# A change to a kernel

A Trainium2 kernel in raw Bass. Each change is traced through the code before it is run; then its result is given, and at the end why.

## The inputs

From the reference program:

~~~python
D_MODEL = 1024
BATCH = 1
SEQ = 512
DEPTH = 1
SSM_WIDTH = 512
SSM_GROUP = 16
SSM_GROUPS = SSM_WIDTH // SSM_GROUP
SSM_STATE = 64
DT_MIN = 0.001
DT_MAX = 0.1
N_HEADS = 8
N_KV_HEADS = 2
HEAD_DIM = 64
Q_PER_KV = N_HEADS // N_KV_HEADS
ATTN_WIDTH = N_HEADS * HEAD_DIM
KV_WIDTH = N_KV_HEADS * HEAD_DIM
WINDOW = 128
BLOCK = 128
SPLITS = (SSM_WIDTH,
          SSM_WIDTH + ATTN_WIDTH,
          SSM_WIDTH + ATTN_WIDTH + KV_WIDTH,
          SSM_WIDTH + ATTN_WIDTH + 2 * KV_WIDTH,
          SSM_WIDTH + ATTN_WIDTH + 2 * KV_WIDTH + D_MODEL)
IN_COLS = SSM_WIDTH + ATTN_WIDTH + 2 * KV_WIDTH + 2 * D_MODEL
N_GROUPS = 4
EXPERTS_PER_GROUP = 4
N_EXPERTS = N_GROUPS * EXPERTS_PER_GROUP
TOP_K = 2
D_EXPERT = 256
EPS = 1e-6
NEG = -1e30
kernel_name = "hybrid_s5_swa_sink_hmoe"
~~~

The reference program's inputs, by name, type and shape:

~~~text
x: float32 [1, 512, 1024]
norm_mix: float32 [1, 1024]
w_in: float32 [1, 1024, 3328]
ssm_lam_re: float32 [1, 32, 64]
ssm_lam_im: float32 [1, 32, 64]
ssm_log_dt: float32 [1, 32]
ssm_b_re: float32 [1, 32, 64, 16]
ssm_b_im: float32 [1, 32, 64, 16]
ssm_c_re: float32 [1, 32, 16, 64]
ssm_c_im: float32 [1, 32, 16, 64]
ssm_d: float32 [1, 512]
w_ssm_glu_val: float32 [1, 512, 1024]
w_ssm_glu_gate: float32 [1, 512, 1024]
q_norm: float32 [1, 64]
k_norm: float32 [1, 64]
attn_sinks: float32 [1, 8]
w_attn_up: float32 [1, 512, 1024]
w_out: float32 [1, 1024, 1024]
norm_ffn: float32 [1, 1024]
w_coarse: float32 [1, 1024, 4]
w_fine: float32 [1, 1024, 16]
w_expert_up: float32 [1, 16, 1024, 512]
w_expert_down: float32 [1, 16, 256, 1024]
~~~

## The kernel

This version passes the check below. Parts that the changes do not touch are left out, as marked.

~~~python
import math
from contextlib import ExitStack
import concourse.bass as bass
from concourse import mybir
F32 = mybir.dt.float32
F32R = mybir.dt.float32r
I32 = mybir.dt.int32
U32 = mybir.dt.uint32
ALU = mybir.AluOpType
ACT = mybir.ActivationFunctionType
AX_X = mybir.AxisListType.X
P = 128
# ... lines 13 to 16 left out
HIDE = 1e30
GELU_IN = math.sqrt(2.0 / math.pi)
GELU_CUBE = 0.044715
def hybrid_layer(nc, x, norm_mix, w_in, lam_re, lam_im, log_dt, b_re, b_im, c_re, c_im, d_skip,
                 w_glu_val, w_glu_gate, q_norm, k_norm, sinks, w_attn_up, w_out, norm_ffn,
                 w_coarse, w_fine, w_up, w_down, out):
    SEQ, D = x.shape[1], x.shape[2]
# ... lines 24 to 27 left out
    GROUPS, STATE = lam_re.shape[1], lam_re.shape[2]
# ... lines 29 to 33 left out
    TCH = 2 * GCH
    HEADS, HD = sinks.shape[1], q_norm.shape[1]
    KVH = 2
    QPK = HEADS // KVH
# ... lines 38 to 47 left out
    NQ = TT * KVH
# ... lines 49 to 52 left out
    with ExitStack() as ctx:
        def sb(name, shape, dt=F32):
            return ctx.enter_context(nc.sbuf_tensor(name, shape, dt))
        def sem(name):
            return ctx.enter_context(nc.semaphore(name))
        SLOT = DC * 512
# ... lines 59 to 61 left out
        sizes = dict(raw=2 * PIECE, pair=4 * PIECE, ht=2 * SLOT, uz=CT_ * 512, qy=4 * 512, gs=SLOT, ga=SLOT, u4=ST * CH,
                     att=3 * 1024, v=TT * KW, kt=KVH * SEQ, rot=4 * SPC * CH // 2, ssm=max(SSM_FLOATS, 4 * DOWN + 6 * 256))
# ... lines 64 to 66 left out
        arenas = [sb("arena_front", [P, n_front]), sb("arena_back", [P, sum(sizes.values()) - n_front])]
# ... lines 68 to 71 left out
        def part(name, start, size, /, **dims):
            o = at[name] + start
            v = arenas[0][:, o:o + size] if name in front else arenas[1][:, o - n_front:o - n_front + size]
            if dims:
                v = v.rearrange("row (%s) -> row %s" % (" ".join(dims), " ".join(dims)),
                                **{k: d for k, d in list(dims.items())[1:]})
            return v
        def rounded(name, where, start, shape):
            return nc.alloc_sbuf_tensor_at(name, shape, F32R, offset=arena_at + 4 * (at[where] + start))
        raw = [part("raw", s * PIECE, PIECE) for s in range(2)]
        places = [("pair", 0), ("pair", 2 * PIECE), ("ht", 0), ("ht", 2 * PIECE)]
        split = rounded("split", "pair", 0, [P, 2, 2, 2, PIECE])
        q_split = rounded("q_split", "gs", 0, [P, 2, 2, PIECE])
# ... lines 85 to 87 left out
        h_high = rounded("h_high", "ht", 0, [P, DC, SEQ])
        h_low = rounded("h_low", "ht", SLOT, [P, DC, SEQ])
        m_high = rounded("m_high", "gs", 0, [P, DC, SEQ])
        m_low = rounded("m_low", "ga", 0, [P, DC, SEQ])
        down = [part("ssm", s * DOWN, DOWN, k=2, n=D) for s in range(2)]
        up_high = [rounded(f"up_high{s}", "gs", s * SLOT, [P, SLOT]) for s in range(2)]
        down_high = [rounded(f"down_high{s}", "ssm", (2 + s) * DOWN, [P, DOWN]) for s in range(2)]
        down_low = [rounded(f"down_low{s}", "ssm", s * DOWN, [P, DOWN]) for s in range(2)]
        x_in = part("gs", 0, SLOT, t=TT, d=D)
        xn = part("ga", 0, SLOT, t=TT, d=D)
        mix_gain = part("qy", 0, D)
        ffn_gain = part("kt", 0, D)
        x2 = part("uz", 0, SLOT, t=TT, d=D)
        ts_gate = part("gs", 0, SLOT, m=DC, t=SEQ)
        ta_gate = part("ga", 0, SLOT, m=DC, t=SEQ)
        uT = part("uz", 0, CT_ * 512, c=CT_, j=SUB, n=CH)
        zT = part("uz", 0, CT_ * 512, c=CT_, t=SEQ)
        qT = part("qy", 0, 4 * 512, h=4, t=SEQ)
        u4 = part("u4", 0, ST * CH, s=ST, n=CH)
        qk_raw = [part("att", 512 * i, 512, h=HEADS, d=HD) for i in range(2)]
        qk_sq = [part("att", 1024 + 512 * i, 512, h=HEADS, d=HD) for i in range(2)]
        qk_nrm = [part("att", 2048 + 512 * i, 512, h=HEADS, d=HD) for i in range(2)]
        v_tok = part("v", 0, TT * KW, t=TT, n=KW)
        kT = part("kt", 0, KVH * SEQ, g=KVH, t=SEQ)
        probs = [part("att", 1024 * i, 1024, h=QPK, k=2 * P) for i in range(2)]
        pT = part("att", 2048, 1024, f=2, h=QPK, q=P)
        def R(i):
            return part("att", i * P, P)[0:ST, :]
# ... lines 116 to 121 left out
        def spart(name, start=0, size=None, /, **dims):
            return part("ssm", ssm[name][0] + start, size or ssm[name][1], **dims)
# ... lines 124 to 133 left out
        xg = [part("raw", D * i, D) for i in range(2)]
        xgT = [part("raw", 2 * D + D * i, D, k=DC, n=P) for i in range(2)]
        xt_high = [rounded("xt_high0", "raw", 2 * D, [P, DC, P]), rounded("xt_high1", "u4", 0, [P, DC, P])]
        xt_low = [rounded("xt_low0", "raw", 3 * D, [P, DC, P]), rounded("xt_low1", "u4", D, [P, DC, P])]
        h2 = [part("u4", D * i, D) for i in range(2)]
        y_out = [part("att", 1280 + D * i, D) for i in range(2)]
        at_high = [rounded(f"at_high{i}", "att", 1280 + 2 * D + 512 * i, [P, 2, P]) for i in range(2)]
        at_low = [rounded(f"at_low{i}", "att", 1280 + 2 * D + 512 * i + 256, [P, 2, P]) for i in range(2)]
        actT = part("att", 1280 + 2 * D, 256, k=2, n=P)
        th_e = [part("ssm", 4 * DOWN + 256 * i, 256) for i in range(2)]
        a1_e = [part("ssm", 4 * DOWN + 512 + 256 * i, 256) for i in range(2)]
        act_e = [part("ssm", 4 * DOWN + 1024 + 256 * i, 256) for i in range(2)]
        pick = [rounded(f"pick{i}", "rot", 512 * i, [P, TT, CAP])[:] for i in range(2)]
        gath = [part("pair", D * i, D) for i in range(2 * TT)]
        ident = sb("ident", [P, P])
# ... lines 149 to 155 stand in the diff
        par_i = sb("par_i", [P, 1], I32)
        par = sb("par", [P, 3])
        half_col = sb("half_col", [P, 16])
        halfpi = sb("halfpi", [P, 1])
        d_col = sb("d_col", [P, CT_])
        qg = sb("qg", [P, 3])
        sink = sb("sink", [P, HEADS])
        ssq = sb("ssq", [P, 2 * TT])
        rstd = sb("rstd", [P, 2 * TT])
        qss = sb("qss", [P, 2 * TT, HEADS])
        qrs = sb("qrs", [P, 2 * TT, HEADS])
        ldt = sb("ldt", [ST, 2, 2])
        prm = sb("prm", [P, 7, ST])
        b_raw = spart("Sre", 0, 512, f=2, s=ST, h=GCH)
        c_raw = spart("Sim", 0, 512, f=2, c=CT_, p=STATE)
        c_exp = part("ga", 0, 1024, f=2, c=CT_, g=2, p=STATE)
        pw = sb("pw", [P, 2, SUB + 1, ST])
        pw_down = sb("pw_down", [P, 2, SUB - 1, ST])
        e1 = sb("e1", [P, 2, 3, ST])
        sc_t = sb("sc_t", [P, 6, ST])
        et = part("rot", 0, 4 * SPC * CH // 2, f=4, s=SPC, n=CH // 2)
        weight_tmp = sb("weight_tmp", [P, SPC, SUB * TCH])
        smx = sb("smx", [P, 2, 6, QPK])
        rw = sb("rw", [P, DC, NG + NE])
        rt = part("att", 0, 12 * TT * NE, f=12, t=TT, e=NE)
        lg = part("att", 768, TT * (NG + NE), t=TT, n=NG + NE)
        rs_ = sb("rs_", [P, 16, TT])
        tg = rounded("tg", "att", 1024, [P, NE, TT, 4])
        pos = sb("pos", [P, NE, TT])
        cnt = sb("cnt", [P, NE])
        flag_f = sb("flag_f", [P, 1])
        flag = sb("flag", [1, 1], I32)
        idx_all = sb("idx_all", [P, NE], U32)
        gate_all = sb("gate_all", [P, NE])
        idx = sb("idx", [P, 2], U32)
        gate = sb("gate", [P, 1])
        dest = sb("dest", [P, 2, TT], U32)
# ... lines 193 to 196 left out
        sc = [bank("sc0"), bank("sc1")]
        mb = [bank("m0"), bank("m1")]
        const_ready = sem("const_ready")
# ... lines 200 to 209 left out
        down_loaded = [sem(f"down_loaded{s}") for s in range(2)]
        sq_done = sem("sq_done")
        var_done = sem("var_done")
        rstd_done = sem("rstd_done")
        xn_done = sem("xn_done")
        pj_full, tp_full = sem("pj_full"), sem("tp_full")
        pj_free = [sem("pj_free0"), sem("pj_free1")]
        tp_free = [sem("tp_free0"), sem("tp_free1")]
        uT_done, u4_loaded = sem("uT_done"), sem("u4_loaded")
# ... lines 219 to 225 stand in the diff
        rows_done, cexp_done, bbd_done = (sem(n) for n in ("rows_done", "cexp_done", "bbd_done"))
        rot_done = sem("rot_done")
        e_done = sem("e_done")
        w1_done, w1T_done, cl_done, toep_done = (sem(n) for n in ("w1_done", "w1T_done", "cl_done", "toep_done"))
        bu_full, bu_read, S_done = sem("bu_full"), sem("bu_read"), sem("S_done")
        y_full, y_evac, z_full, yv_done = (sem(n) for n in ("y_full", "y_evac", "z_full", "yv_done"))
        z_sq, z_arg, z_th, z_done = (sem(n) for n in ("z_sq", "z_arg", "z_th", "z_done"))
        mg_full, mg_act, mg_free, merged_done = (sem(n) for n in ("mg_full", "mg_act", "mg_free", "merged_done"))
        x2_done = sem("x2_done")
# ... lines 235 to 253 left out
        pj_order, tp_order = [], []
        for t in range(TT):
            tp_order += [("h", t, f) for f in range(2)]
        pj_order += [("u", c) for c in range(CT_)]
        tp_order += [("prm",), ("ct", 0), ("ct", 1)]
        for j in range(2 * TT):
            pj_order += [("qkv", j)]
            if j >= 2:
                tp_order += [("qkt", j - 2)]
        tp_order += [("qkt", j) for j in range(2 * TT - 2, 2 * TT)]
        for i in range(2 * DC + 1):
            if i < 2 * DC:
                pj_order += [("gate", i)]
            if i % 4 == 0 and i < 2 * DC:
                tp_order += [("w", i // 4, 0), ("w", i // 4, 1)]
            if i % 4 == 2:
                tp_order += [("k", i // 4)]
            if i % 2 == 1:
                tp_order += [("pt", i // 2, f) for f in range(2 if i // 2 >= KVH else 1)]
            if i % 2 == 0 and i >= 2:
                pj_order += [("av", i // 2 - 1)]
        n_pj, n_tp = len(pj_order), len(tp_order)
        def uses(order, key):
            n = order.index(key)
            return n, n % 2, n // 2
# ... lines 279 to 284 left out
        P_U, P_QKV, P_G, P_M, P_OUT = 0, 2, 5, 5 + DC, 5 + 2 * DC
# ... lines 286 to 293 left out
        ring = [part(name, o, SLOT) for name, o in (places[split_place(P_OUT + e)] for e in range(4))]
        up_low = [rounded(f"up_low{e}", *places[split_place(P_OUT + e)], [P, SLOT]) for e in range(4)]
# ... lines 296 to 315 left out
        def split_high(n):
# ... lines 317 to 319 left out
            elif P_QKV < n < P_G:
                nc.scalar.wait_ge(tp_full, tp_order.index(("ct", 1)) + 1)
# ... lines 322 to 324 left out
            nc.scalar.activation(w_high[split_place(n)][:, 0:z], raw[n % 2][:, 0:z], ACT.Copy).then_inc(high_done, 1)
# ... lines 326 to 350 left out
        def _(sp):
# ... lines 352 to 378 left out
            sp.dma_start(sink[:], sinks[0:1, :].broadcast_to([P, HEADS])).then_inc(small_loaded, 16)
# ... lines 380 to 435 left out
        def _(g):
            n_pool = [0]
            def link(ins):
                n_pool[0] += 1
                ins.then_inc(pool_chain, 1)
                g.wait_ge(pool_chain, n_pool[0])
            g.memset(half_col[:], -0.5).then_inc(const_ready, 1)
            g.memset(halfpi[:], math.pi / 2).then_inc(const_ready, 1)
            link(g.memset(ident[:], 0.0))
            g.affine_select(out=ident[:], in_=ident[:], compare_op=ALU.not_equal, fill=1.0, base=0,
                            pattern=[[-1, P]], channel_multiplier=1).then_inc(const_ready, 1)
            g.iota(par_i[:], pattern=[[0, 1]], base=0, channel_multiplier=1).then_inc(const_ready, 1)
            g.wait_ge(const_ready, 1)
            def inverse_root(dst, src, width, ready, n, done):
                g.wait_ge(ready, n)
                g.tensor_tensor(dst, src, half_col[:, 0:width], ALU.pow).then_inc(done, 1)
            for t in range(TT):
                inverse_root(rstd[:, t:t + 1], ssq[:, t:t + 1], 1, var_done, t + 1, rstd_done)
            split_low(g, 0)
            link(g.memset(ones[:], 1.0))
            g.affine_select(out=before[:], in_=ones[:], compare_op=ALU.is_gt, fill=0.0, base=0,
                            pattern=[[1, P]], channel_multiplier=-1).then_inc(const_ready, 1)
            g.iota(slot_no[:], pattern=[[1, CAP]], base=0, channel_multiplier=0,
                   allow_small_or_imprecise_dtypes=True).then_inc(const_ready, 1)
            g.iota(tok_id[:], pattern=[[P, TT]], base=0, channel_multiplier=1,
                   allow_small_or_imprecise_dtypes=True).then_inc(const_ready, 1)
            g.iota(e_no[:], pattern=[[1, NE]], base=0, channel_multiplier=0,
# ... lines 463 to 474 stand in the diff
                    g.wait_ge(S_done, c)
                g.memset(Ec[:, :, 0:1], 1.0)
                link(g.memset(Es[:, :, 0:1], 0.0))
                g.tensor_copy(Ec[:, :, 1:2], e1[:, 0, 2, s0].rearrange("p (s o) -> p s o", o=1))
                link(g.tensor_copy(Es[:, :, 1:2], e1[:, 1, 2, s0].rearrange("p (s o) -> p s o", o=1)))
                m = 1
                while m < CH // 2:
                    er, ei = Ec[:, :, m:m + 1], Es[:, :, m:m + 1]
                    tq = et[:, :, :, 0:1]
# ... lines 484 to 499 left out
                g.sem_inc(e_done, 1)
            g.wait_ge(rot_done, 1)
            rotations(0)
            for j in range(2 * TT):
                H = KVH if j < TT else HEADS
# ... lines 505 to 512 left out
            def gather(e2, e, n_free):
# ... lines 514 to 517 left out
                g.sem_inc(gather_turn, 1)
# ... lines 519 to 553 left out
            with g.If(over > 0):
                with g.Fori(0, MORE * NE) as b:
                    g.wait_ge(o_idx, b + 1)
                    g.sem_inc(gather_turn, 1)
# ... lines 558 to 574 left out
        def _(act):
# ... lines 576 to 580 left out
            act.activation(ldt[:, 1, :], ldt[:, 0, :], ACT.Exp).then_inc(prm_act, 1)
            act.wait_ge(prm_dve, 1)
            act.activation(R(5), R(2), ACT.Exp).then_inc(prm_act, 1)
            act.activation(R(6), R(2), ACT.Exp, scale=float(SUB)).then_inc(prm_act, 1)
# ... lines 585 to 588 left out
            act.wait_ge(const_ready, 2)
            act.activation(R(7), R(4), ACT.Sin).then_inc(prm_act, 1)
            act.activation(R(8), R(9), ACT.Sin, scale=-1.0, bias=halfpi[0:ST, :]).then_inc(prm_act, 1)
            for n in range(2 * TT):
                t, f = n // 2, n % 2
                m, b, _ = uses(tp_order, ("h", t, f))
                act.wait_ge(tp_full, m + 1)
                act.activation(h_high[:, 4 * f:4 * f + 4, t * P:(t + 1) * P], tp[b][:].rearrange("p (k n) -> p k n", k=4),
                               ACT.Copy).then_inc(h_high_done, 1)
                if n == 1:
                    split_high(0)
            split_high(1)
            for c in range(CT_):
                n, b, _ = uses(pj_order, ("u", c))
                act.wait_ge(pj_full, n + 1)
                act.activation(uT[:, c].rearrange("p j n -> p n j"), pj[b][:].rearrange("p (n j) -> p n j", j=SUB),
                               ACT.Copy).then_inc(pj_free[b], 1)
                act.wait_ge(pj_free[b], uses(pj_order, ("u", c))[2] + 1)
                act.sem_inc(uT_done, 1)
# ... lines 608 to 613 stand in the diff
                act.wait_ge(pj_full, n + 1)
                if j >= 2:
                    act.wait_ge(qk_norm, j - 1)
                act.activation(qk_sq[j % 2][:, 0:W // HD, :], pj[b][:, 0:W], ACT.Square).then_inc(qk_evac, 1)
                if j < TT:
                    act.activation(v_tok[:, j, :], pj[b][:, KW:2 * KW], ACT.Copy).then_inc(v_done, 1)
                act.activation(qk_raw[j % 2][:, 0:W // HD, :], pj[b][:, 0:W], ACT.Copy).then_inc(pj_free[b], 1)
                if j in SPLITS:
                    split_high(SPLITS[j])
            def high_zy(n, ready, count):
                act.wait_ge(ready, count)
                dst, src = zy_parts(h_high)[n]
                act.activation(dst, src, ACT.Copy).then_inc(zy_high, 1)
            for i in range(2 * DC + 1):
                if i < 2 * DC:
                    n, b, used = uses(pj_order, ("gate", i))
                    act.wait_ge(pj_full, n + 1)
                    dst = ts_gate[:, i, :] if i < DC else ta_gate[:, i - DC, :]
                    act.activation(dst, pj[b][:], ACT.Tanh, scale=0.5).then_inc(pj_free[b], 1)
                    if i % 2 == 0:
                        split_high(P_G + 1 + i // 2)
                    act.wait_ge(pj_free[b], used + 1)
                    act.sem_inc(gates_done, 1)
                    if i == 2 * DC - 1:
                        high_zy(0, z_done, CT_ - 1)
                if i % 4 == 0 and i < 2 * DC:
# ... lines 640 to 642 left out
                    for f in range(2):
                        n, b, _ = uses(tp_order, ("w", c, f))
                        act.wait_ge(tp_full, n + 1)
                        act.activation(w1T[:, f], tp[b][:], ACT.Copy).then_inc(tp_free[b], 1)
                        act.wait_ge(tp_free[b], uses(tp_order, ("w", c, f))[2] + 1)
                        act.sem_inc(w1T_done, 1)
                if i % 4 == 2:
                    c = i // 4
                    n, b, _ = uses(tp_order, ("k", c))
                    act.wait_ge(tp_full, n + 1)
# ... lines 653 to 656 left out
                    for j in range(SUB):
                        ins = act.activation(toep[j * TCH:(j + 1) * TCH, :, j * TCH:], kps[:, :, 0:(SUB - j) * TCH], ACT.Copy)
                        ins.then_inc(toep_done if j < SUB - 1 else tp_free[b], 1)
                    act.wait_ge(tp_free[b], uses(tp_order, ("k", c))[2] + 1)
                    act.sem_inc(toep_done, 1)
                if i % 2 == 0 and i >= 2:
                    a = i // 2 - 1
                    n, b, _ = uses(pj_order, ("av", a))
                    act.wait_ge(pj_full, n + 1)
                    blk, kv = a // KVH, a % KVH
                    act.activation(qT[:, 2 * kv:2 * kv + 2, blk * P:(blk + 1) * P],
                                   pj[b][:, 0:2 * P].rearrange("p (h q) -> p h q", h=2), ACT.Copy).then_inc(pj_free[b], 1)
                    act.wait_ge(pj_free[b], uses(pj_order, ("av", a))[2] + 1)
                    act.sem_inc(av_done, 1)
                    if a == NQ - 1:
                        high_zy(2, av_done, NQ)
                if i % 2 == 0 and i < 2 * DC:
# ... lines 674 to 681 stand in the diff
                if i % 2 == 0 and i < 2 * DC:
                    a = i // 2
                    W = 2 * P if a >= KVH else P
                    act.wait_ge(sum_ready, a + 1)
                    for h in range(QPK):
                        act.activation(probs[a % 2][:, h, 0:W], probs[a % 2][:, h, 0:W], ACT.Copy,
                                       scale=smx[:, a % 2, 5, h:h + 1]).then_inc(p_done, 1)
                if i % 4 == 0 and i >= 4:
                    c = i // 4 - 1
# ... lines 691 to 693 left out
                    act.activation(tb[2], tb[2], ACT.Tanh, scale=GELU_IN).then_inc(z_th, 1)
                if i % 2 == 1:
                    a = i // 2
                    if a:
                        act.wait_ge(pj_full, uses(pj_order, ("av", a - 1))[0] + 1)
                    for f in range(2 if a >= KVH else 1):
                        n, b, _ = uses(tp_order, ("pt", a, f))
                        act.wait_ge(tp_full, n + 1)
                        act.activation(pT[:, f], tp[b][:], ACT.Copy).then_inc(tp_free[b], 1)
                        act.wait_ge(tp_free[b], uses(tp_order, ("pt", a, f))[2] + 1)
                        act.sem_inc(pT_done, 1)
                if i % 4 == 3:
                    c = i // 4
                    act.wait_ge(y_full, c + 1)
                    act.activation(tb[0], mb[0][:], ACT.Copy).then_inc(y_evac, 1)
                    if c == CT_ - 1:
                        high_zy(1, av_done, NQ - KVH)
            high_zy(3, z_done, CT_)
            def merged_high(m):
                act.wait_ge(merged_done, m + 1)
                act.activation(m_high[:, m, :], merge_tmp(m)[:, 1, :], ACT.Copy).then_inc(m_high_done, 1)
            for m in range(DC):
# ... lines 716 to 719 left out
                act.activation(merge_tmp(m)[:, 0, :], merge_banks(m)[0][:], ACT.Tanh, scale=0.25).then_inc(mg_act, 1)
# ... lines 721 to 725 left out
            for t in range(TT):
                act.wait_ge(x2_done, NOUT * (t + 1))
                act.activation(part("att", t % 2 * D, D), x2[:, t, :], ACT.Square, accum_out=ssq[:, TT + t:TT + t + 1]).then_inc(sq_done, 1)
# ... lines 729 to 732 left out
                act.activation(h2[t % 2], xg[t % 2], ACT.Copy, scale=rstd[:, TT + t:TT + t + 1]).then_inc(h2_scaled, 1)
                act.wait_ge(h2_scaled, t + 1)
                act.dma_start(h2_rows[t * P:(t + 1) * P, :], h2[t % 2]).then_inc(h2_stored[t], 16)
            def high_up(e4, e, rnd, h):
# ... lines 737 to 740 left out
                act.activation(up_high[e4 % 2][:, half(h)], ring[e4][:, half(h)], ACT.Copy).then_inc(up_high_done, 1)
            def high_down(e4, e, rnd):
# ... lines 743 to 745 left out
                act.activation(down_high[e4 % 2][:], down[e4 % 2].rearrange("p k n -> p (k n)"), ACT.Copy).then_inc(down_high_done, 1)
            def high_rows(e4, e):
                for f in range(2):
                    act.wait_ge(xt_full, e * 2 + (f + 1))
                    act.activation(xt_high[e4 % 2][:, 4 * f:4 * f + 4, :], tp[f][:].rearrange("p (k n) -> p k n", k=4),
                                   ACT.Copy).then_inc(xt_high_done, 1)
            def high_act(e4, e):
                act.wait_ge(at_full, e + 1)
                act.activation(at_high[e4 % 2][:], sc[1][:, 0:2 * P].rearrange("p (k n) -> p k n", k=2), ACT.Copy).then_inc(at_high_done, 1)
            def rows_out(e4, e, n_store):
# ... lines 756 to 759 left out
                for h in range(2):
                    act.activation(y_out[b][:, h * 512:(h + 1) * 512], mb[h][:], ACT.Copy,
                                   scale=gate_all[:, bass.ds(e, 1)]).then_inc(y_scaled, 1)
                act.wait_ge(y_scaled, (e + 1) * 2)
                act.dma_start(y_rows[bass.ds(e * CAP, CAP), :], y_out[b]).then_inc(y_stored[b], 16)
            def step(r, e, rnd, before=True, two_before=True, last=False):
# ... lines 766 to 774 left out
                act.activation(th_e[r % 2], pj[r % 2][:, 0:DE], ACT.Tanh, scale=0.5).then_inc(th_done, 1)
# ... lines 776 to 783 left out
            act.activation(rt[:, 0, :, 0:NG], rt[:, 0, :, 0:NG], ACT.Exp).then_inc(r_act, 1)
            act.wait_ge(r_dve, 2)
            act.activation(rs_[:, 6, :], rs_[:, 6, :], ACT.Exp).then_inc(r_act, 1)
# ... lines 787 to 799 left out
            with act.If(over > 0):
                for b in range(2):
                    act.wait_ge(y_stored[b], 8 * NE)
                with act.Fori(0, MORE) as j:
                    with act.Fori(0, NE) as e:
                        act.wait_ge(o_up, j * NE + e + 1)
                        act.activation(th_e[0], pj[0][:, 0:DE], ACT.Tanh, scale=0.5).then_inc(o_th, 1)
                        act.wait_ge(o_at, j * NE + e + 1)
                        act.activation(actT, sc[1][:, 0:2 * P].rearrange("p (k n) -> p k n", k=2), ACT.Copy).then_inc(o_atd, 1)
                        act.wait_ge(o_dn, j * NE + e + 2)
                        for h in range(2):
                            act.activation(y_out[0][:, h * 512:(h + 1) * 512], mb[h][:], ACT.Copy,
                                           scale=gate[:, 0:1]).then_inc(o_y, 1)
# ... lines 813 to 816 left out
        def _(v):
            n_dve = [0]
            def mark(ins):
                n_dve[0] += 1
                ins.then_inc(dve_chain, 1)
            def settle():
                v.wait_ge(dve_chain, n_dve[0])
            def link(ins):
                mark(ins)
                settle()
            tt, ts, stt = v.tensor_tensor, v.tensor_scalar, v.scalar_tensor_tensor
            def scale_tile(t):
                v.wait_ge(rstd_done, t + 1)
                stt(xn[:, t, :], x_in[:, t, :], rstd[:, t:t + 1], mix_gain, ALU.mult, ALU.mult).then_inc(xn_done, 1)
            def norm2(t):
# ... lines 832 to 835 left out
                if t >= 2:
                    v.wait_ge(h2_scaled, t - 1)
                    v.wait_ge(tp_full, n_tp + 2 * (t - 1))
# ... lines 839 to 842 left out
            def norm2_turned(t):
                if t >= 2:
                    v.wait_ge(lg_full, t - 1)
                for f in range(2):
                    v.wait_ge(tp_full, n_tp + 2 * t + f + 1)
                    v.tensor_copy(xgT[t % 2][:, 4 * f:4 * f + 4, :], tp[f][:].rearrange("p (k n) -> p k n", k=4)
                                  ).then_inc(h2T_done, 1)
            def mean_var(dst, n):
                ts(dst, dst, 1.0 / n, EPS, ALU.mult, ALU.add).then_inc(var_done, 1)
# ... lines 852 to 900 left out
            v.sem_inc(rows_done, 1)
            split_low(v, 1)
            v.wait_ge(const_ready, 4)
# ... lines 904 to 911 left out
            v.sem_inc(cexp_done, 1)
            n, b, used = uses(tp_order, ("prm",))
            v.wait_ge(tp_full, n + 1)
# ... lines 915 to 922 left out
            def cmul(dst, a, b_, tmp):
# ... lines 924 to 928 left out
                mark(tt(dst[0], tmp(0), tmp(1), ALU.subtract))
                mark(tt(dst[1], tmp(2), tmp(3), ALU.add))
# ... lines 931 to 936 left out
            v.sem_inc(rot_done, 1)
# ... lines 938 to 954 left out
            v.sem_inc(bbd_done, 1)
            for gl in range(2):
                ps = slice(gl * STATE, (gl + 1) * STATE)
                cs = slice(gl * GCH, (gl + 1) * GCH)
                mark(tt(Bre[ps, :, cs], bt[0][ps], bt[1][ps], ALU.subtract))
                mark(tt(Bim[ps, :, cs], bt[2][ps], bt[3][ps], ALU.add))
            settle()
            split_low(v, 2)
            for f, dst in enumerate((Cre, Cim)):
                n, b, used = uses(tp_order, ("ct", f))
                v.wait_ge(tp_full, n + 1)
                v.tensor_copy(dst, tp[b][:].rearrange("p (s c) -> p s c", c=TCH)).then_inc(tp_free[b], 1)
# ... lines 967 to 969 left out
            def qk_variance(j):
                H = KVH if j < TT else HEADS
                v.wait_ge(qk_evac, j + 1)
                link(v.tensor_reduce(qss[:, j, 0:H], qk_sq[j % 2][:, 0:H, :], AX_X, ALU.add))
                ts(qss[:, j, 0:H], qss[:, j, 0:H], 1.0 / HD, EPS, ALU.mult, ALU.add).then_inc(qk_var, 1)
            def qk_normalise(j):
                _, b, used = uses(pj_order, ("qkv", j))
# ... lines 977 to 979 left out
                if j < TT:
                    k2 = qk_nrm[j % 2][:, 0:2 * KVH, :].rearrange("p (g r) d -> p g r d", r=2)
                    for r in range(2):
                        mark(tt(k2[:, :, r, :], qk_raw[j % 2][:, 0:2, :], bc(rb[:, 0:2], [P, 2, HD]), ALU.mult))
                else:
                    mark(tt(qk_nrm[j % 2], qk_raw[j % 2], bc(rb, [P, HEADS, HD]), ALU.mult))
                settle()
                v.sem_inc(qk_norm, 1)
            def qk_turned(j):
                n, b, used = uses(tp_order, ("qkt", j))
                v.wait_ge(tp_full, n + 1)
                t = j % TT
                nh = KVH if j < TT else HEADS // 2
                src = tp[b][:, 0:nh * P].rearrange("p (h n) -> p h n", h=nh)
                if j < TT:
                    v.tensor_copy(kT[:, :, t * P:(t + 1) * P], src).then_inc(tp_free[b], 1)
                else:
                    ts(qT[:, :, t * P:(t + 1) * P], src, qg[:, 2:3], None, ALU.mult).then_inc(tp_free[b], 1)
                v.wait_ge(tp_free[b], used + 1)
                v.sem_inc(qT_done, 1)
            def input_weights(c):
                s0 = slice(c * SPC, (c + 1) * SPC)
                if c:
                    v.wait_ge(tp_full, uses(tp_order, ("w", c - 1, 1))[0] + 1)
# ... lines 1004 to 1009 left out
                v.sem_inc(w1_done, 1)
# ... lines 1011 to 1015 left out
            def output_weights(c):
# ... lines 1017 to 1024 left out
                t = [lt(k, SUB) for k in range(4)]
                mark(tt(t[0], cr, a, ALU.mult))
                mark(tt(t[1], cn, b_, ALU.mult))
                mark(tt(t[2], cn, a, ALU.mult))
                mark(tt(t[3], cr, b_, ALU.mult))
                settle()
                mark(tt(CLre[:, :, 1:, :], t[0], t[1], ALU.add))
                mark(tt(CLim[:, :, 1:, :], t[2], t[3], ALU.subtract))
                settle()
                v.sem_inc(cl_done, 1)
# ... lines 1035 to 1054 stand in the diff
                tt(st(2), snk, st(0), ALU.subtract).then_inc(m_ready, 1)
            def softmax_sum(a):
                st = lambda i: smx[:, a % 2, i, :]
                v.wait_ge(exp_done, (QPK + 1) * (a + 1))
                link(tt(st(4), st(4), st(3), ALU.add))
                v.reciprocal(st(5), st(4)).then_inc(sum_ready, 1)
            def scan_tile(c):
                v.wait_ge(bu_full, c + 1)
                v.wait_ge(e_done, c + 1)
                if c:
                    v.wait_ge(z_done, c)
                X, Y = (mb[i][:].rearrange("p (q n) -> p q n", q=SPC) for i in range(2))
# ... lines 1067 to 1071 left out
                v.sem_inc(bu_read, 1)
# ... lines 1073 to 1094 left out
                v.sem_inc(S_done, 1)
            def low_zy(n):
                v.wait_ge(zy_high, n + 1)
                dst, src = zy_parts(h_low)[n]
                tt(dst, src, zy_parts(h_high)[n][0].bitcast(F32), ALU.subtract).then_inc(zy_low, 1)
            def gelu(c):
# ... lines 1101 to 1103 left out
                stt(f1, uc, d_col[:, c:c + 1], mb[1][:], ALU.mult, ALU.add).then_inc(yv_done, 1)
# ... lines 1105 to 1114 left out
                stt(zT[:, c, :].rearrange("p (n j) -> p j n", j=SUB), f2.rearrange("p (j n) -> p j n", j=SUB), 1.0,
# ... lines 1116 to 1149 left out
            def merged_low(m):
# ... lines 1151 to 1153 left out
                v.sem_inc(m_low_done, 1)
            v.wait_ge(gates_done, 2 * DC)
            for m in range(DC):
# ... lines 1157 to 1164 left out
                v.sem_inc(mg_free, 1)
                link(stt(t3[:, 1, :], ts_gate[:, m, :], 1.0, t3[:, 1, :], ALU.add, ALU.mult))
                stt(t3[:, 1, :], t3[:, 1, :], 0.25, t3[:, 2, :], ALU.mult, ALU.add).then_inc(merged_done, 1)
# ... lines 1168 to 1171 left out
            for t in range(TT):
                if t:
                    norm2(t - 1)
                for p_ in range(NOUT):
# ... lines 1176 to 1182 left out
                    else:
                        v.wait_ge(pj_full, n_pj + NOUT * t + p_ // 2 * 2 + 2)
                        got = pj[p_ // 2][:, (1 - p_ % 2) * 256:(2 - p_ % 2) * 256]
                    stt(xs, got, 0.5, xs, ALU.mult, ALU.add).then_inc(x2_done, 1)
# ... lines 1187 to 1190 left out
            v.wait_ge(const_ready, 10)
# ... lines 1192 to 1211 left out
            v.wait_ge(const_ready, 10)
# ... lines 1213 to 1225 left out
            v.sem_inc(r_pe, 1)
# ... lines 1227 to 1247 left out
            def fill_lists(k):
# ... lines 1249 to 1258 left out
                v.tensor_reduce(gate_all[:, lo:hi], got[:, :, 1:3], AX_X, ALU.add).then_inc(idx_done, 1)
# ... lines 1260 to 1278 left out
            def swiglu(e4, e):
                b = e4 % 2
                v.wait_ge(th_done, e + 1)
                stt(a1_e[b], th_e[b], 1.0, pj[b][:, 0:DE], ALU.add, ALU.mult).then_inc(act_done, 1)
                v.wait_ge(act_done, e * 2 + 1)
                stt(act_e[b], a1_e[b], 0.5, pj[b][:, DE:UP_N], ALU.mult, ALU.mult).then_inc(act_done, 1)
# ... lines 1285 to 1320 left out
            with v.If(over > 0):
                for b in range(2):
                    v.wait_ge(y_stored[b], 8 * NE)
                with v.Fori(0, MORE) as j:
                    ts(pos[:], pos[:], float(-CAP), None, ALU.add).then_inc(o_pos, 1)
                    v.wait_ge(o_pos, j + 1)
                    v.sem_inc(gather_turn, 1)
                    with v.Fori(0, NE) as e:
# ... lines 1329 to 1332 left out
                        v.tensor_copy(idx[:, 0:1], sc[0][:, 128:129])
                        v.tensor_reduce(gate[:, 0:1], sc[0][:, 129:131], AX_X, ALU.add).then_inc(o_idx, 1)
# ... lines 1335 to 1339 left out
                        stt(a1_e[0], th_e[0], 1.0, pj[0][:, 0:DE], ALU.add, ALU.mult).then_inc(o_act, 1)
                        v.wait_ge(o_act, (j * NE + e) * 2 + 1)
                        stt(act_e[0], a1_e[0], 0.5, pj[0][:, DE:UP_N], ALU.mult, ALU.mult).then_inc(o_act, 1)
# ... lines 1343 to 1353 left out
        def _(pe):
            def fill(order, frees, key):
                n, b, used = uses(order, key)
# ... lines 1357 to 1359 left out
            pe.wait_ge(const_ready, 3)
            for t in range(TT):
                pe.wait_ge(xn_done, t + 1)
                for f in range(2):
                    b = fill(tp_order, tp_free, ("h", t, f))
                    for k in range(4):
                        ins = pe.transpose(tp[b][:, k * P:(k + 1) * P], xn[:, t, (4 * f + k) * P:(4 * f + k + 1) * P], ident[:])
                    ins.then_inc(tp_full, 1)
            def product(dst, terms, first=True, last=True):
                for i, ((sh, sl), (mh, ml)) in enumerate(terms):
                    pe.matmul(dst, sh, mh, start=first and i == 0, stop=False)
                    pe.matmul(dst, sh, ml, start=False, stop=False)
                    ins = pe.matmul(dst, sl, mh, start=False, stop=last and i == len(terms) - 1)
# ... lines 1373 to 1380 left out
            for c in range(CT_):
# ... lines 1382 to 1384 left out
                b = fill(pj_order, pj_free, ("u", c))
# ... lines 1386 to 1388 left out
                if c == 0:
                    b = fill(tp_order, tp_free, ("prm",))
                    pe.wait_ge(rows_done, 1)
                    for i, src in enumerate((13, 14, 15, 16, 6, 8, 7)):
                        ins = pe.transpose(tp[b][:, i * ST:(i + 1) * ST], R(src), ident[0:ST, 0:ST])
                    ins.then_inc(tp_full, 1)
                if c == 2:
                    pe.wait_ge(cexp_done, 1)
                    for f in range(2):
                        b = fill(tp_order, tp_free, ("ct", f))
                        for g in range(CT_):
                            ins = pe.transpose(tp[b][:, g * P:(g + 1) * P], c_exp[:, f, g].rearrange("p g s -> p (g s)"), ident[:])
                        ins.then_inc(tp_full, 1)
            def turn_qk(j):
                pe.wait_ge(qk_norm, j + 1)
                b = fill(tp_order, tp_free, ("qkt", j))
                for k in range(KVH if j < TT else HEADS // 2):
                    ins = pe.transpose(tp[b][:, k * P:(k + 1) * P],
                                       qk_nrm[j % 2][:, 2 * k:2 * k + 2, :].rearrange("p h d -> p (h d)"), ident[:])
                ins.then_inc(tp_full, 1)
            for j in range(2 * TT):
                b = fill(pj_order, pj_free, ("qkv", j))
                tok = slice(j % TT * P, (j % TT + 1) * P)
                if j < TT:
                    if j == 0:
                        piece_ready(P_QKV)
                    dst, w, at_k = pj[b][:, 0:256], piece_w(P_QKV, k=DC, n=256), lambda w, k: both(w, k, slice(None))
                else:
                    if j == TT:
                        piece_ready(P_QKV + 1)
                        piece_ready(P_QKV + 2)
                    dst = pj[b][:].rearrange("p (s n) -> p s n", s=2)
                    w = [q_split[:, :, f].rearrange("p s (k n) -> p s k n", k=DC) for f in range(2)]
                    at_k = lambda w, k: both(w, slice(None), k, slice(None))
                product(dst, [(both(h_hl, k, tok), at_k(w, k)) for k in range(DC)]).then_inc(pj_full, 1)
                if j >= 2:
                    turn_qk(j - 2)
            def scores(a):
                blk, kv = a // KVH, a % KVH
# ... lines 1428 to 1440 stand in the diff
                pe.wait_ge(p_done, QPK * (a + 1))
                for f in range(2 if blk else 1):
                    b = fill(tp_order, tp_free, ("pt", a, f))
                    for h in range(QPK):
                        ins = pe.transpose(tp[b][:, h * P:(h + 1) * P], probs[a % 2][:, h, f * P:(f + 1) * P], ident[:])
                    ins.then_inc(tp_full, 1)
            n_pt = [0]
            def values(a):
                blk, kv = a // KVH, a % KVH
                nf = 2 if blk else 1
# ... lines 1451 to 1453 left out
                b = fill(pj_order, pj_free, ("av", a))
                ph = pT.rearrange("p f (a b) q -> p f b a q", b=2)
                for odd in range(2):
                    for f in range(nf):
                        ins = pe.matmul(pj[b][odd * HD:(odd + 1) * HD, 0:2 * P].rearrange("p (a q) -> p a q", a=2),
                                        v_tok[:, blk - nf + 1 + f, kv * HD:(kv + 1) * HD], ph[:, f, odd],
                                        start=f == 0, stop=f == nf - 1)
                ins.then_inc(pj_full, 1)
            def turn_input_weights(c):
                pe.wait_ge(w1_done, c + 1)
                for f in range(2):
                    b = fill(tp_order, tp_free, ("w", c, f))
                    for q in range(SPC):
                        ins = pe.transpose(tp[b][:, q * P:(q + 1) * P], w1[:, f, q].rearrange("p i c -> p (i c)"), ident[:])
                    ins.then_inc(tp_full, 1)
            def own_inputs(c):
                pe.wait_ge(cl_done, c + 1)
                b = fill(tp_order, tp_free, ("k", c))
                for q in range(SPC):
                    s = c * SPC + q
                    dst = tp[b][0:TCH, q * P:(q + 1) * P]
                    pe.matmul(dst, Bre[:, s, :], CLre[:, q, 0:SUB, :], start=True, stop=False)
                    ins = pe.matmul(dst, Bim[:, s, :], CLim[:, q, 0:SUB, :], start=False, stop=True)
                ins.then_inc(tp_full, 1)
# ... lines 1478 to 1487 left out
            def chunk_outputs(c):
# ... lines 1489 to 1491 left out
                for q in range(SPC):
                    dst = yb[:, :, q * TCH:(q + 1) * TCH]
                    pe.matmul(dst, u4[:, c * SPC + q, :], toep[:, q, :], start=q == 0, stop=False, skip_group_check=True)
                for q in range(SPC):
                    dst = yb[:, :, q * TCH:(q + 1) * TCH]
                    pe.matmul(dst, Sre[:, q, :], CLre[:, q, 1:, :], start=False, stop=False, skip_group_check=True)
                    ins = pe.matmul(dst, Sim[:, q, :], CLim[:, q, 1:, :], start=False, stop=q == SPC - 1, skip_group_check=True)
                ins.then_inc(y_full, 1)
            def turn_outputs(c):
                pe.wait_ge(y_evac, c + 1)
                yt = tb[0].rearrange("p q n -> p (q n)")
                for j in range(SUB):
                    ins = pe.transpose(mb[1][:, j * P:(j + 1) * P], yt[:, j * P:(j + 1) * P], ident[:])
                ins.then_inc(z_full, 1)
            for i in range(2 * DC + 1):
                if i < 2 * DC:
# ... lines 1508 to 1510 left out
                    b = fill(pj_order, pj_free, ("gate", i))
# ... lines 1512 to 1522 left out
                    chunk_inputs(i // 4)
                if i % 4 == 2:
                    own_inputs(i // 4)
                if i % 2 == 0 and i < 2 * DC:
                    scores(i // 2)
                if i % 2 == 1:
                    if i % 4 == 3:
                        chunk_outputs(i // 4)
                    turn_probs(i // 2)
# ... lines 1532 to 1538 stand in the diff
                piece_ready(P_M + m)
                w = piece_w(P_M + m, f=3, k=4, n=P)
                G, V, A = merge_banks(m)
                early = CT_ - 1 if m == 0 else 0
                if early:
                    pe.wait_ge(zy_low, 1)
                    for f, dst in ((0, G), (1, V)):
                        product(dst[:], [(both(w, f, k, slice(None)), both(h_hl, k, slice(None))) for k in range(early)], last=False)
                for f, dst, k0, done in ((2, A, CT_, 0), (0, G, 0, early), (1, V, 0, early)):
                    if m == 0:
                        pe.wait_ge(zy_low, 3 if f == 2 else 4)
                    product(dst[:], [(both(w, f, k, slice(None)), both(h_hl, k0 + k, slice(None))) for k in range(done, 4)],
                            first=not done).then_inc(mg_full, 1)
            m_hl = (m_high, m_low)
            def turn_norm2(t):
# ... lines 1554 to 1559 left out
                for f in range(2):
                    for k in range(4):
                        ins = pe.transpose(tp[f][:, k * P:(k + 1) * P], xg[t % 2][:, (4 * f + k) * P:(4 * f + k + 1) * P], ident[:])
                    ins.then_inc(tp_full, 1)
            def router(t):
                pe.wait_ge(h2T_done, 2 * (t + 1))
                for k in range(DC):
                    ins = pe.matmul(sc[0][:, t * (NG + NE):(t + 1) * (NG + NE)], xgT[t % 2][:, k, :], rw[:, k, :],
                                    start=k == 0, stop=k == DC - 1)
                ins.then_inc(lg_full, 1)
            for t in range(TT):
                for p_ in range(NOUT):
                    if t == 0:
                        piece_ready(P_OUT + p_)
                    w = piece_w(P_OUT + p_, k=DC, n=256)
                    n = NOUT * t + p_
# ... lines 1576 to 1585 left out
                    elif p_ % 2 == 0:
                        pe.wait_ge(x2_done, n - 1 if n == NOUT else n - 2)
                        w2 = [x[:, p_ // 2].rearrange("p s (k n) -> p s k n", k=DC) for x in (out_high, out_low)]
                        product(pj[p_ // 2][:].rearrange("p (s n) -> p s n", s=2),
                                [(both(m_hl, k, tok), both(w2, slice(None), k, slice(None))) for k in range(DC)]).then_inc(pj_full, 2)
                    if t and p_ == NOUT // 2 - 1:
                        turn_norm2(t - 1)
                    if t and p_ == NOUT - 1:
# ... lines 1594 to 1597 left out
            pe.wait_ge(const_ready, 10)
            flat = lambda i: rt[:, i].rearrange("p t e -> p (t e)")
            pe.matmul(sc[0][:, 0:TT * NE], before[:], flat(6), start=True, stop=False)
            pe.matmul(sc[0][:, 0:TT * NE], ones[:], flat(7), start=False, stop=True).then_inc(lg_full, 1)
# ... lines 1602 to 1606 left out
            def place_list(e):
# ... lines 1608 to 1610 left out
                for t in range(TT):
                    ins = pe.matmul(sc[k % 2][:, c0:c0 + 4], pick[e % 2][:, t, :], tg[:, e, t, :], start=t == 0, stop=t == TT - 1)
                ins.then_inc(idx_full, 1)
            def turn_rows(e4, e, n_rows):
                pe.wait_ge(gathered[e4 % 2], n_rows)
                for f in range(2):
                    if not (isinstance(e, int) and e == 0):
                        pe.wait_ge(xt_done, e * 2 + (f - 1))
                    for k in range(4):
                        ins = pe.transpose(tp[f][:, k * P:(k + 1) * P], xg[e4 % 2][:, (4 * f + k) * P:(4 * f + k + 1) * P], ident[:])
# ... lines 1621 to 1637 left out
            def turn_act(n4, e):
# ... lines 1639 to 1642 left out
                for k in range(2):
                    ins = pe.transpose(sc[1][:, k * P:(k + 1) * P], act_e[e4 % 2][:, k * P:(k + 1) * P], ident[:])
# ... lines 1645 to 1680 left out
            pe.sem_inc(o_dn, 1)
# ... lines 1682 to 1733 left out
~~~

## The check

Each version is built for the chip and then run in the instruction-level simulator with its race detector on. The run must end, and the outputs must be finite and agree with the reference within bounds. A version can fail by a data race, a semaphore race, a deadlock, NaN or inf, wrong values, a read of memory that it has not written, or a refusal by the build. The simulator fills memory that was never written with NaN and refuses most reads of bytes that still belong to an earlier tile.

## Change 1, to the kernel above

~~~diff
--- before.py
+++ after.py
@@ -149,7 +149,9 @@
         before = sb("before", [P, P])
         ones = sb("ones", [P, P])
         slot_no = sb("slot_no", [P, CAP])
-        neg_dist = sb("neg_dist", [P, 2 * P])
+        neg_dist = sb("neg_dist", [P, 2 * P], F32R)
+        dist_raw = part("rot", 0, 2 * P)
+        slope_eye = rounded("slope_eye", "ga", SLOT - HEADS * P, [P, HEADS, P])
         tok_id = sb("tok_id", [P, TT])
         e_no = sb("e_no", [P, NE])
         e_rev = sb("e_rev", [P, NE])
@@ -219,7 +221,8 @@
         qk_evac, qk_var, qk_rstd, qk_norm = sem("qk_evac"), sem("qk_var"), sem("qk_rstd"), sem("qk_norm")
         v_done, qT_done = sem("v_done"), sem("qT_done")
         gates_done = sem("gates_done")
-        sc_full, sc_read, m_ready, exp_done, p_done = (sem(n) for n in ("sc_full", "sc_read", "m_ready", "exp_done", "p_done"))
+        sc_full, m_ready, exp_done, p_done = (sem(n) for n in ("sc_full", "m_ready", "exp_done", "p_done"))
+        slopes_done = sem("slopes_done")
         sum_ready = sem("sum_ready")
         pT_done, av_done = sem("pT_done"), sem("av_done")
         prm_act, prm_dve = sem("prm_act"), sem("prm_dve")
@@ -463,12 +466,13 @@
                    allow_small_or_imprecise_dtypes=True).then_inc(const_ready, 1)
             g.iota(e_rev[:], pattern=[[-1, NE]], base=NE, channel_multiplier=0,
                    allow_small_or_imprecise_dtypes=True).then_inc(const_ready, 1)
-            link(g.iota(neg_dist[:], pattern=[[1, 2 * P]], base=-P, channel_multiplier=-1,
+            link(g.iota(dist_raw, pattern=[[1, 2 * P]], base=-P, channel_multiplier=-1,
                         allow_small_or_imprecise_dtypes=True))
-            link(g.affine_select(out=neg_dist[:], in_=neg_dist[:], compare_op=ALU.is_ge, fill=-HIDE, base=P,
+            link(g.affine_select(out=dist_raw, in_=dist_raw, compare_op=ALU.is_ge, fill=-HIDE, base=P,
                                  pattern=[[-1, 2 * P]], channel_multiplier=1))
-            g.affine_select(out=neg_dist[:], in_=neg_dist[:], compare_op=ALU.is_ge, fill=-HIDE, base=-1,
+            g.affine_select(out=neg_dist[:], in_=dist_raw, compare_op=ALU.is_ge, fill=-HIDE, base=-1,
                             pattern=[[1, 2 * P]], channel_multiplier=-1).then_inc(const_ready, 1)
+            g.wait_ge(const_ready, 10)
             def rotations(c):
                 s0 = slice(c * SPC, (c + 1) * SPC)
                 if c:
@@ -608,6 +612,8 @@
                 if c == 2:
                     split_high(2)
             split_high(P_QKV + 1)
+            for h in range(HEADS):
+                act.activation(slope_eye[:, h, :], ident[:], ACT.Copy, scale=2.0 ** (-8.0 * (h + 1) / HEADS)).then_inc(slopes_done, 1)
             for j in range(2 * TT):
                 n, b, _ = uses(pj_order, ("qkv", j))
                 W = KW if j < TT else AW
@@ -674,8 +680,10 @@
                     a = i // 2
                     W = 2 * P if a >= KVH else P
                     act.wait_ge(m_ready, 2 * (a + 1))
+                    if a >= 2:
+                        act.wait_ge(tp_full, uses(tp_order, ("pt", a - 2, 1 if (a - 2) >= KVH else 0))[0] + 1)
                     for h in range(QPK):
-                        act.activation(probs[a % 2][:, h, 0:W], probs[a % 2][:, h, 0:W], ACT.Exp,
+                        act.activation(probs[a % 2][:, h, 0:W], sc[h % 2][:, (h // 2) * 2 * P:(h // 2) * 2 * P + W], ACT.Exp,
                                        bias=smx[:, a % 2, 1, h:h + 1],
                                        accum_out=smx[:, a % 2, 4, h:h + 1]).then_inc(exp_done, 1)
                     act.activation(smx[:, a % 2, 3, :], smx[:, a % 2, 2, :], ACT.Exp).then_inc(exp_done, 1)
@@ -1035,20 +1043,12 @@
             def score_max(a):
                 blk, kv = a // KVH, a % KVH
                 W = 2 * P if blk else P
-                p_ = probs[a % 2]
-                k0 = 2 * P - W
-                if a >= 2:
-                    v.wait_ge(tp_full, uses(tp_order, ("pt", a - 2, 1 if (a - 2) >= KVH else 0))[0] + 1)
-                v.wait_ge(const_ready, 10)
                 v.wait_ge(sc_full, a + 1)
-                for h in range(QPK):
-                    slope = 2.0 ** (-8.0 * (kv * QPK + h + 1) / HEADS)
-                    mark(stt(p_[:, h, 0:W], neg_dist[:, k0:], slope,
-                             sc[h % 2][:, (h // 2) * 2 * P:(h // 2) * 2 * P + W], ALU.mult, ALU.add))
+                st = lambda i: smx[:, a % 2, i, :]
+                for b in range(2):
+                    mark(v.tensor_reduce(smx[:, a % 2, 0, b::2], sc[b][:].rearrange("p (h k) -> p h k", h=2)[:, :, 0:W],
+                                         AX_X, ALU.max))
                 settle()
-                v.sem_inc(sc_read, 1)
-                st = lambda i: smx[:, a % 2, i, :]
-                link(v.tensor_reduce(st(0), p_[:, :, 0:W], AX_X, ALU.max))
                 snk = sink[:, kv * QPK:(kv + 1) * QPK]
                 link(tt(st(0), st(0), snk, ALU.max))
                 ts(st(1), st(0), -1.0, None, ALU.mult).then_inc(m_ready, 1)
@@ -1428,13 +1428,16 @@
                 W = 2 * P if blk else P
                 t0 = blk * P
                 pe.wait_ge(qT_done, 2 * TT)
+                pe.wait_ge(const_ready, 10)
+                pe.wait_ge(slopes_done, HEADS)
                 if a:
-                    pe.wait_ge(sc_read, a)
+                    pe.wait_ge(exp_done, (QPK + 1) * a)
                 for h in range(QPK):
                     hh = kv * QPK + h
                     ps = slice((hh % 2) * HD, (hh % 2) * HD + HD)
-                    ins = pe.matmul(sc[h % 2][:, (h // 2) * 2 * P:(h // 2) * 2 * P + W], qT[ps, hh // 2, t0:t0 + P],
-                                    kT[ps, kv, t0 + P - W:t0 + P], start=True, stop=True)
+                    dst = sc[h % 2][:, (h // 2) * 2 * P:(h // 2) * 2 * P + W]
+                    pe.matmul(dst, slope_eye[:, hh, :], neg_dist[:, 2 * P - W:], start=True, stop=False)
+                    ins = pe.matmul(dst, qT[ps, hh // 2, t0:t0 + P], kT[ps, kv, t0 + P - W:t0 + P], start=False, stop=True)
                 ins.then_inc(sc_full, 1)
             def turn_probs(a):
                 blk = a // KVH
@@ -1532,7 +1535,7 @@
                 if i % 2 == 0 and i >= 2:
                     values(i // 2 - 1)
             pe.wait_ge(gates_done, 2 * DC)
-            pe.wait_ge(sc_read, NQ)
+            pe.wait_ge(exp_done, (QPK + 1) * NQ)
             for m in range(DC):
                 if m >= 2:
                     pe.wait_ge(mg_free, m - 1)
~~~

### Trace

1. The diff in order.
- `neg_dist` becomes F32R. `dist_raw` is added at `rot`[0:256] and `slope_eye` (F32R, [P, 8, P]) at `ga`[3072:4096].
- `sc_read` goes and `slopes_done` comes.
- Pool builds the distances in `dist_raw`, writes the last select into `neg_dist`, and waits `const_ready` 10.
- ACT writes eight scaled identities into `slope_eye` before the qkv loop.
- ACT's Exp reads `sc` directly into `probs`, with a moved `tp_full` wait.
- DVE `score_max` reduces both `sc` banks and drops its stt, its `tp_full` wait and its `const_ready` wait.
- PE adds one biasing matmul per head and waits on `const_ready`, `slopes_done` and `exp_done`.
- PE's wait before the merge becomes `exp_done` 40.

2. Pool constants. The increments are half_col 1, halfpi 2, ident 3, par_i 4, before 5, slot_no 6, tok_id 7, e_no 8, e_rev 9 and neg_dist 10. Each link orders one `dist_raw` step before the next. `et` also begins at `rot`[0], and `rotations(0)` comes after the new `wait_ge(const_ready, 10)`. With SPC=4 and CH=128, `rot` holds 1024 floats, so 256 fit. The overlap with `et` closes.

3. Arithmetic of the bias. Column m of `slope_eye[:, hh]` should hold slope at row m, so the product is slope * neg_dist[m, n]. Slopes 2^-1 to 2^-8 and integer distances are simple values, and 0 * -1e30 is zero, not NaN. Both operands are F32R in SBUF, and the output is at most 256 columns of one bank. The second matmul has start=False on columns whose bits the first set. Head h=2 clears bank `sc0` bits with its start, but h=0 is already complete there, and bits are cleared, not data, as the Trainium skill's PSUM page states. This arithmetic is sound if `slope_eye` still holds its contents.

4. Does ACT read `ident` safely? ACT itself waited only for `const_ready` 2, but it has also waited for `tp_full` from the "h" transposes, and PE waited for 3 before those. This closes.

5. Score handshake.
- a=0: PE fills `sc`, `sc_full` 1; DVE reduces and gives `m_ready` 2; ACT writes `probs[0]` and raises `exp_done` to 5.
- a=1: PE waits for 5, so no bank is refilled while ACT reads it.
- a=4: ACT waits for the "pt" transposes of a=2 before overwriting `probs[0]`; PE issued those at i=5, ahead of scores(4) at i=8, so there is no cycle.
- a=7: PE waits for 35; the later wait is 40 = 5*8, the full count.
The strided write `smx[..., 0, b::2]` gives heads 0,2 and 1,3, matching `sc[h % 2]` and `h // 2`. Rewriting `smx` for a follows `exp_done` 5a, which covers all exponentials of a-2. The DVE/ACT bank pairing is kept apart by `m_ready` and `exp_done`. Dropping DVE's `const_ready` wait costs nothing here, as DVE no longer reads `neg_dist` and PE now waits.

6. Who else owns `ga`[3072:4096]? SLOT = 8*512 = 4096.
- `xn[:, 3]` lies there; its last reads are the "h" transposes, which ACT has waited for.
- `ta_gate` blocks m=6 and m=7 lie at 3072:3584 and 3584:4096. Gate i=14 overwrites heads 0 to 3, last read by scores(6) at i=12. Gate i=15 overwrites heads 4 to 7, last read by scores(7) at i=14. ACT waits `pj_full` of the gate product, which PE issues after those scores, and the Trainium skill's TensorE page says matmuls complete in program order. The gates close.
- `c_exp` is `ga`[0:1024], disjoint.

7. Is `q_split` also there? It is `rounded("q_split", "gs", 0, [P, 2, 2, PIECE])`. `piece_w(P_QKV, k=DC, n=256)` is 2048 floats, and `gath` places eight 1024-float rows in `pair` = 4*PIECE; the fourth raw row too fits two PIECEs of 2048. PIECE = 2048 agrees with all of these and with `split` of 8*PIECE covering `pair` plus `ht` = 8192. So `q_split` is 8192 floats, while `gs` is only 4096. `gs` and `ga` are neighbours in `sizes`, and `up_high{s}` at `"gs", s * SLOT` relies on the same adjacency. The second half of `q_split` is therefore all of `ga`.
PE uses `q_split[:, :, f]` with f picking high or low and s the piece. Index [1, 1] begins at 3*2048 = 6144, which is `ga`[2048:4096]: the low part of piece P_QKV+2 = 4. Its last 1024 floats are exactly `slope_eye`.

8. Which is written last? ACT's order is split_high(0), (1), (2), then `split_high(P_QKV + 1)` = 3, then the `slope_eye` loop, then the qkv loop with `if j in SPLITS: split_high(SPLITS[j])`. The gate loop starts at `P_G + 1 + 0` = 6, so pieces 4 and 5 can only be split inside the qkv loop, after the slopes. PE reads piece 4 from `q_split` at j=TT=4 after `piece_ready(P_QKV + 2)`. The low part needs the rounded high part, so it is produced after split_high(4). The body of `split_low` is left out, but PE must read its product in that place. Thus the residuals of k=4..7 in the piece replace all eight scaled identities before j=4.

9. Race or wrong values? ACT is strict FIFO, and the low split depends on `high_done` raised after the slope writes; PE reads after both piece readiness and `slopes_done`. The accesses look ordered, so the overwrite is silent. Nothing rewrites `slope_eye` before scores(0).

10. Effect at a=0, h=0. The stationary operand is now weight residuals, dense over 128 rows. Each score receives a sum of residual * neg_dist[k, n], and many of those rows hold -1e30. With residuals near 1e-5 the sums are around 1e25 in magnitude, of either sign, which is finite in fp32. The causal mask and ALiBi slope are gone; q.k is lost beneath them. The row maximum or the sink bounds every exponent at zero, and the sum has at least one term of 1, so no NaN arises. Attention output is simply wrong for every block.

11. Weighing. The handshake, the gate overlap and the constants hold. The overlap of `slope_eye` with the low half of query piece 4 is met on every schedule and has no ordering gap that would show first as a race. The forecast is finite wrong values; a race reported from unseen split lines is the lesser alternative.

Verdict before the run: it gives wrong values (chance of passing: 6 in 100).

### Result

The version read memory that it had not written, or went out of bounds.

~~~text
RuntimeError: Attempt to read data for sbuf tensor slope_eye_71 (id: 35) accessed memory that's potentially conflicting with
  - q_split_50 (line 80, 
~~~

## Trying a fix

Steps 7 and 8 found it: the message, cut after "(line 80, ", names `slope_eye` (id 35) against `q_split`; line 80 is the return in `rounded`. The repair can write the identities after PE's last `q_split` read. ACT's `pj_full` wait at j=7 already orders that, without another 1024 floats.

~~~diff
--- before.py
+++ after.py
@@ -613,6 +613,4 @@
                     split_high(2)
             split_high(P_QKV + 1)
-            for h in range(HEADS):
-                act.activation(slope_eye[:, h, :], ident[:], ACT.Copy, scale=2.0 ** (-8.0 * (h + 1) / HEADS)).then_inc(slopes_done, 1)
             for j in range(2 * TT):
                 n, b, _ = uses(pj_order, ("qkv", j))
@@ -627,4 +625,6 @@
                 if j in SPLITS:
                     split_high(SPLITS[j])
+            for h in range(HEADS):
+                act.activation(slope_eye[:, h, :], ident[:], ACT.Copy, scale=2.0 ** (-8.0 * (h + 1) / HEADS)).then_inc(slopes_done, 1)
             def high_zy(n, ready, count):
                 act.wait_ge(ready, count)
~~~

After the qkv loop, both query pieces have been read, so `slope_eye` keeps its bytes until gates 14 and 15, which follow scores(6) and scores(7). `slopes_done` still reaches 8, and ACT gains no wait; PE issues the qkv products that ACT's loop waits for before scores(0), so no cycle appears. No space is added. The remaining risk is a left-out user of `ga`, or a fault in the new bias or Exp handshake that the first error hid; both look less likely than a pass. Chance of passing: 80 in 100.

The patched version passed the check.

The pass confirms that `slope_eye` written after the qkv loop keeps its bytes until its readers, and that the new bias and Exp handshake holds in the simulator; the patched version was not run on a chip. The patch cures the fault with no new wait and keeps the whole change. The left-out users of `ga` were not read, only exercised by the run. The bodies of `split_high` and `split_low`, which write `q_split`, are also partly or wholly left out; that `q_split` holds those bytes rests on the message.

## Why change 1 failed

The rule is that bytes shared by two tensors, here two made by `rounded`, belong to the last writer. The stated check refuses most reads under the other name, however well the accesses are ordered. Before the change nothing of the scores lay in `ga`: DVE took the slope as the scalar of its stt and the distances from `neg_dist`.

A chip would be harmed: by the code, the matmul would take weight residuals as its stationary operand and give wrong scores (not run).

The trace in hindsight. Steps 6 to 8 reached the real cause. Step 11 went wrong on how it is met first: "The forecast is finite wrong values". Steps 10 and 11 followed the residuals into the scores without applying the stated check, which refuses most reads of bytes that another tensor wrote last. The names, the starting places and the check were printed; the value of `PIECE` stands in left-out lines, and step 7 worked it out from the sizes of other tensors.

Step 10's sizes, "residuals near 1e-5" and "around 1e25", were assumed; no run shows them.

Step 9's "The accesses look ordered" agrees with the message, which names no race. Its conclusion, "so the overwrite is silent", is false under this check: order between the writers does not make the read legal. Step 5's handshake and step 6's gate overlap are in the patched version unchanged, and it passed.

To carry over. When a change places a new named tensor at a fixed offset in a shared arena, list every tensor whose full extent covers those bytes, neighbouring regions included, and check which name wrote them last before each read. In this simulator a stale owner is refused on most reads, as a read of another tile's bytes, before it can show as wrong values.
